# A change to a kernel

A Trainium2 kernel in raw Bass. Each change is traced through the code before it is run; then its result is given, and at the end why.

## The inputs

From the reference program:

~~~python
D_MODEL = 1024
BATCH = 1
SEQ = 512
DEPTH = 2
N_MIXERS = 2
MEM_LEN = 256
EPS = 1e-6
A_HEADS = 12
A_KV_HEADS = 2
A_HEAD_DIM = 64
WINDOW = 128
BLOCK = 128
N_BUCKETS = 32
MAX_DISTANCE = 128
B_QK_HEADS = 3
B_V_HEADS = 6
B_HEAD_DIM = 128
B_CONV = 4
CHUNK = 64
X_HEADS = 4
X_HEAD_DIM = 64
D_FF = 2816
FFN_CONV = 3
A_Q = A_HEADS * A_HEAD_DIM
A_KV = A_KV_HEADS * A_HEAD_DIM
X_Q = X_HEADS * X_HEAD_DIM
B_QK = B_QK_HEADS * B_HEAD_DIM
B_V = B_V_HEADS * B_HEAD_DIM
B_QKV = 2 * B_QK + B_V
IN_A = A_Q + 2 * A_KV + X_Q
IN_B = B_QKV + B_V + 2 * B_V_HEADS + X_Q
MIX_WIDTH = A_Q + X_Q
N_A_LAYERS = (DEPTH + 1) // 2
N_B_LAYERS = DEPTH // 2
kernel_name = "hybrid_swa_sink_deltanet_memxattn_convglu"
_drawn_inputs = setup_inputs
def setup_inputs(seed: int = 0) -> dict:
    key = jax.random.key(seed)
    ks = jax.random.split(key, 24)
    f32 = jnp.float32
    def dense(k, shape, fan_in):
        return jax.random.normal(k, shape, f32) * (fan_in ** -0.5)
    def gain(k, shape):
        return 1.0 + 0.02 * jax.random.normal(k, shape, f32)
    dt = jnp.exp(jax.random.uniform(ks[13], (N_B_LAYERS, B_V_HEADS), f32,
                                    math.log(1e-3), math.log(1e-1)))
    return {
        'x': jax.random.normal(ks[0], (BATCH, SEQ, D_MODEL), f32),
        'mem': jax.random.normal(ks[1], (BATCH, MEM_LEN, D_MODEL), f32),
        'rel_bias': 0.5 * jax.random.normal(ks[2], (N_BUCKETS, A_HEADS), f32),
        'norm_mix_g': gain(ks[3], (DEPTH, D_MODEL)),
        'norm_mem_g': gain(ks[4], (DEPTH, D_MODEL)),
        'w_mem_kv': dense(ks[5], (DEPTH, D_MODEL, 2 * X_Q), D_MODEL),
        'w_out': dense(ks[6], (DEPTH, MIX_WIDTH, D_MODEL), MIX_WIDTH),
        'w_in_a': dense(ks[7], (N_A_LAYERS, D_MODEL, IN_A), D_MODEL),
        'sinks_a': 0.5 * jax.random.normal(ks[8], (N_A_LAYERS, A_HEADS), f32),
        'w_in_b': dense(ks[9], (N_B_LAYERS, D_MODEL, IN_B), D_MODEL),
        'conv_qkv_b': dense(ks[10], (N_B_LAYERS, B_CONV, B_QKV), B_CONV),
        'a_log_b': jnp.log(jax.random.uniform(ks[11], (N_B_LAYERS, B_V_HEADS), f32, 1.0, 16.0)),
        'dt_bias_b': dt + jnp.log(-jnp.expm1(-dt)),
        'out_norm_g_b': gain(ks[12], (N_B_LAYERS, B_HEAD_DIM)),
        'norm_ffn_g': gain(ks[14], (DEPTH, D_MODEL)),
        'w_gate_up': dense(ks[15], (DEPTH, D_MODEL, 2 * D_FF), D_MODEL),
        'ffn_conv_w': dense(ks[16], (DEPTH, FFN_CONV, D_FF), FFN_CONV),
        'ffn_conv_b': 0.02 * jax.random.normal(ks[17], (DEPTH, D_FF), f32),
        'w_down': dense(ks[18], (DEPTH, D_FF, D_MODEL), D_FF),
        'final_norm_g': gain(ks[19], (D_MODEL,)),
    }
def setup_inputs(seed=0):
    import zlib
    import numpy as np
    out = dict(_drawn_inputs(seed))
    spreads = {}
    factors = {'norm_mix_g': 3.614,
     'norm_mem_g': 8.0,
     'sinks_a': 8.0,
     'out_norm_g_b': 23.719,
     'ffn_conv_b': 11.119,
     'final_norm_g': 8.057,
     'norm_ffn_g': 7.537}
    for name, (base, spread) in spreads.items():
        noise = np.random.default_rng([zlib.crc32(name.encode()), seed]).standard_normal(out[name].shape)
        drawn = base * np.exp(spread * noise) if base else spread * noise
        out[name] = jnp.asarray(drawn.astype(out[name].dtype))
    for name, factor in factors.items():
        out[name] = (out[name] * factor).astype(out[name].dtype)
    return out
~~~

## The kernel

This version passes the check below. Parts that the changes do not touch are left out, as marked.

~~~python
import math
from contextlib import ExitStack
import concourse.bass as bass
import concourse.mybir as mybir
# ... lines 5 to 10 stand in the diff
P = 128
D_MODEL, SEQ, MEM, D_FF = 1024, 512, 256, 2816
KD = D_MODEL // P
NB = SEQ // P
MT = MEM // P
FT = D_FF // P
EPS = 1e-6
A_HEADS, A_KV, DH = 12, 2, 64
# ... lines 19 to 21 left out
QKH, VH, DK = 3, 6, 128
B_TAPS, F_TAPS = 4, 3
NQKV = 2 * QKH + VH
LEVELS = 7
# ... lines 26 to 29 left out
DOWN_AT = [sum(DOWN_K[:i]) for i in range(4)]
# ... lines 31 to 39 left out
IDENT, ONES, TRI, CAUSAL, FLIP, LEVEL0 = range(6)
# ... lines 41 to 57 left out
def program(nc, xT, memT, params, consts, rel_bias, onehot, w_mem, w_in_a, w_in_b, w_ba, w_out, w_gu,
            w_dn, outT):
    ctx = ExitStack()
    with ctx:
        def sb(name, shape, dt=F32, at=None):
            return (at or ctx).enter_context(nc.sbuf_tensor(name, shape, dt))
        def psum(name):
            return ctx.enter_context(nc.psum_tensor(name, [P, 512], F32))
        def sem(name):
            return ctx.enter_context(nc.semaphore(name))
        h = sb("h", [P, KD, SEQ])
        with ExitStack() as at:
            decay, amat, tmat, attn = (sb(x, [P, VH, P], at=at) for x in ("decay", "amat", "tmat", "attn"))
            zneg, umat, attn_t = (sb(x, [P, 2, VH, P], at=at) for x in ("zneg", "umat", "attn_t"))
# ... lines 72 to 75 left out
        xh = sb("xh", [P, KD, SEQ], F32R)
        xl = sb("xl", [P, KD, SEQ], F32R)
# ... lines 78 to 81 left out
        ssq = sb("ssq", [P, SEQ])
        rinv = sb("rinv", [P, SEQ])
        raw = sb("raw", [P, RAW, KD * P])
# ... lines 85 to 92 stand in the diff
        mem_k = sb("mem_k", [P, 2, MT, MEM])
        mem_v = sb("mem_v", [P, 2, MT, 2 * P])
        ident, ones = con[:, IDENT, :], con[:, ONES, :]
        def col(name, i=0, n=1):
            a = COL[name] + i
            return par[:, a:a + n] if isinstance(a, int) else par[:, bass.ts(a, 1)]
# ... lines 99 to 110 left out
        with ExitStack() as at:
# ... lines 112 to 119 left out
            bias = sb("bias", [P, A_HEADS, 2 * P], at=at)
# ... lines 121 to 127 left out
        with ExitStack() as at:
# ... lines 129 to 131 left out
            qkv = sb("qkv", [P, NQKV, SEQ], at=at)
            with ExitStack() as early:
                craw = sb("craw", [P, 2, SEQ + 3], at=early)
                cacc = sb("cacc", [P, 2, SEQ], at=early)
# ... lines 136 to 142 stand in the diff
        concat = {0: (ch0, cl0), 1: (ch1, cl1)}
        softmax_bufs = {0: (s0, pt0, small0), 1: (s1, pt1, small1)}
        MAXI, NEG, TOTAL, INV, SINK_D, SINK_E = range(6)
        LOGIT, ABS, EXP_ABS, EXP_B, EXP_A, LN, BETA, SOFT, NEG_G, GC, EXP_GC, NBE = range(12)
        banks = [psum(f"bank{i}") for i in range(8)]
        gemm_out = banks[0:2]
        score_banks = [banks[2:4], banks[0:2]]
# ... lines 150 to 155 stand in the diff
        slab_done = sem("slab_done")
        tile_out = sem("tile_out")
        sq_ready, sq_summed = sem("sq_ready"), sem("sq_summed")
        x_hi, x_lo = sem("x_hi"), sem("x_lo")
        stat_sum, stat_root, r_ready = sem("stat_sum"), sem("stat_root"), sem("r_ready")
        mem_sq, mem_sum, mem_stat, mem_root = (sem(x) for x in ("mem_sq", "mem_sum", "mem_stat", "mem_root"))
        mem_norm, mem_hi, mem_lo = sem("mem_norm"), sem("mem_hi"), sem("mem_lo")
        bias_mm, bias_row, bias_out, bias_in = (sem(x) for x in ("bias_mm", "bias_row", "bias_out", "bias_in"))
        bias_set = sem("bias_set")
        eps_set, v_turned, v_tok = sem("eps_set"), sem("v_turned"), sem("v_tok")
        sc_ready, max_ready, p_ready, pn_ready = (sem(x) for x in ("sc_ready", "max_ready", "p_ready", "pn_ready"))
        tp_ready, pt_ready, ov_ready = sem("tp_ready"), sem("pt_ready"), sem("ov_ready")
# ... lines 168 to 174 stand in the diff
        bias_rows = nc.dram_tensor("bias_rows", [A_HEADS, BIAS_PAD], F32, kind="Internal").ap()
        def gain(e, m):
            name = ("mix_g", "ffn_g", "mix_g", "ffn_g", "fin_g")[e]
# ... lines 178 to 185 left out
        L2 = range(2 * QKH)
        LV = range(1, LEVELS)
# ... lines 188 to 203 stand in the diff
            "act": {2: ["delta"], 3: ["square"], 5: ["norm ln", "norm inverse"], 6: ["hi"]},
            "dve": {1: ["R"], 4: ["state"], 6: ["out", "gated", "lo"]},
            "pool": {}}
        AFTER_FIRST = {"pe": 1, "act": 0, "dve": 3, "pool": 1}
        def exists(name, lv, c):
            return not (name in ("kS", "R") and c == 0 or name == "state" and c == NB - 1
                        or name in ("ZT", "T") and lv == LEVELS - 1)
# ... lines 211 to 222 stand in the diff
                NUMBER[who, x] = n + 1
        told = dict.fromkeys(ENGINE_STEP, 0)
        def step(who, name, c, ins):
            told[who] += 1
            assert told[who] == NUMBER[who, (name, c)], (who, name, c)
            ins.then_inc(ENGINE_STEP[who], 1)
        def after(eng, who, name, c=None):
            eng.wait_ge(ENGINE_STEP[who], NUMBER[who, (name, c)])
        def flat(t):
            return t.rearrange("p a t -> p (a t)")
        def third(bank):
            return bank[:, 0:3 * P].rearrange("p (a t) -> p a t", a=3)
        def heads(hf):
            return slice(3 * hf, 3 * hf + 3)
# ... lines 237 to 268 left out
        def _(sp):
# ... lines 270 to 288 left out
            sp.dma_start(con[:], consts).then_inc(par_in, 16)
# ... lines 290 to 309 left out
        def _(pool):
# ... lines 311 to 333 left out
        def _(act):
# ... lines 335 to 346 left out
            def root(e):
# ... lines 348 to 361 left out
            def attention(layer):
# ... lines 363 to 365 left out
                for t in range(n + 3):
                    if 2 <= t < n + 2:
                        u = t - 2
                        kind, b, _ = groups[layer][u]
# ... lines 370 to 389 left out
                    if t >= 3:
# ... lines 391 to 394 left out
                        act.activation(ch[:, first:first + 2, b * P:(b + 1) * P],
                                       mixed[u % 2][:, 0:2 * P].rearrange("p (a q) -> p a q", a=2),
                                       ACT.Copy).then_inc(c_hi, 1)
            def mixer(layer):
                name = f"gu{layer}"
                g0, f0 = TILE0[name], layer * FT
                def post(j, i):
                    q, f = j // 2, 2 * i + j // 2
                    if j % 2 == 0:
                        act.wait_ge(tile_out, g0 + j + 1 + 4 * i)
                        act.activation(gacc[:, q, :], graw[:, q, 0:SEQ], ACT.Identity,
                                       bias=col("bias_f", f + f0),
                                       scale=col("conv_f", f + layer * F_TAPS * FT)).then_inc(tap0, 1)
                        act.wait_ge(conv_ready, CONV0[name] + q + 1 + 2 * i)
                        act.activation(gsil[:, q, :], gacc[:, q, :], ACT.Silu).then_inc(silu_ready, 1)
                    else:
                        act.wait_ge(a_ready, f0 + q + 1 + 2 * i)
                        act.activation(row(ah, f), gup[:, q, :], ACT.Copy).then_inc(a_hi, 1)
                slab_steps(act, name, cut_hi, post)
            def deltanet():
                squares = [decay, amat, tmat, attn, umat[:, 0], umat[:, 1]]
# ... lines 416 to 463 stand in the diff
                        after(act, "pe", "delta", c)
                        for hf in HALF:
                            ins = act.activation(flat(delta[:, heads(hf), :]), banks[5 + hf][:, 0:3 * P], ACT.Copy)
# ... lines 467 to 472 left out
                    elif lv == 5:
                        after(act, "pe", "norm", c)
                        for hf in HALF:
                            ins = act.activation(flat(osq[:, heads(hf), :]), banks[5 + hf][:, 0:3 * P], ACT.Ln,
                                                 bias=eps[:], scale=1.0 / DK)
                        step("act", "norm ln", c, ins)
                        after(act, "act", "norm ln", c)
                        step("act", "norm inverse", c, act.activation(osq[:], osq[:], ACT.Exp, scale=-0.5))
# ... lines 481 to 490 stand in the diff
            act.activation(m_sq[:], mT[:], ACT.Square).then_inc(mem_sq, 1)
            cut_hi(0)
# ... lines 493 to 497 left out
            for layer in range(2):
                act.wait_ge(mem_norm, layer + 1)
                act.activation(mh[:, layer], mn[:, layer], ACT.Copy).then_inc(mem_hi, 1)
# ... lines 501 to 513 left out
            def conv_post(k, i):
                act.wait_ge(tile_out, TILE0["in1"] + k + 1 + 4 * i)
                act.activation(cacc[:, k % 2, :], craw[:, k % 2, 0:SEQ], ACT.Copy,
                               scale=col("conv_b", 4 * i + k)).then_inc(tap0, 1)
                act.wait_ge(conv_ready, CONV0["in1"] + k + 1 + 4 * i)
                act.activation(row(qkv, 4 * i + k), cacc[:, k % 2, :], ACT.Silu).then_inc(silu_ready, 1)
            n0 = SLAB0["in1"]
            with act.Fori(0, NQKV // 4) as i:
                for j in range(4):
                    cut_hi(n0 + j + CUT, 4 * i)
# ... lines 524 to 536 stand in the diff
            root(3)
# ... lines 538 to 541 left out
        def _(dve):
            steps = [0]
            def then_wait(ins):
                steps[0] += 1
                ins.then_inc(v_step, 1)
                dve.wait_ge(v_step, steps[0])
            def cut_lo(n, more=0):
                dve.wait_ge(hi_cut, n + 1 + more)
                w = slab_k(n) * P
                dve.tensor_tensor(wl[:, n % CUT, :w], raw[:, n % RAW, :w], wh[:, n % CUT, :w].bitcast(F32),
                                  ALU.subtract).then_inc(lo_cut, 1)
            def sum_and_lo(e, m):
                dve.wait_ge(sq_ready, KD * e + 1 + m)
                dve.tensor_tensor(ssq[:], ssq[:], sq[:], ALU.add).then_inc(sq_summed, 1)
# ... lines 556 to 560 left out
            def inverse_rms(e):
                dve.wait_ge(stat_root, e + 1)
                dve.reciprocal(rinv[:], rms[:]).then_inc(r_ready, 1)
                dve.wait_ge(r_ready, e + 1)
            def residual(name, e):
                n0, g0 = SLAB0[name], TILE0[name]
                then_wait(dve.memset(ssq[:], 0.0))
# ... lines 568 to 570 left out
                def add(j, i):
# ... lines 572 to 601 left out
            def attention(layer):
# ... lines 603 to 605 left out
                for t in range(n + 3):
                    if t < n:
# ... lines 608 to 613 left out
                        if kind == "self":
# ... lines 615 to 620 left out
                            then_wait(ins)
                            then_wait(dve.tensor_scalar(sm[:, NEG, :], sm[:, MAXI, :], -1.0, None, ALU.mult))
# ... lines 623 to 626 left out
                        else:
# ... lines 628 to 631 left out
                            then_wait(ins)
                            dve.tensor_scalar(sm[:, NEG, :], sm[:, MAXI, :], -1.0, None, ALU.mult)\
                               .then_inc(max_ready, 1)
                    if 1 <= t <= n:
# ... lines 636 to 640 left out
                        if kind == "self":
                            then_wait(dve.tensor_tensor(sm[:, SINK_D, :], sm[:, TOTAL, :], sm[:, SINK_E, :], ALU.add))
                            total = SINK_D
                        then_wait(dve.reciprocal(sm[:, INV, :], sm[:, total, :]))
# ... lines 645 to 648 left out
                    if t >= 3:
# ... lines 650 to 653 left out
                        dve.tensor_tensor(cl[:, first:first + 2, q],
                                          mixed[(t - 3) % 2][:, 0:2 * P].rearrange("p (a q) -> p a q", a=2),
                                          ch[:, first:first + 2, q].bitcast(F32), ALU.subtract).then_inc(c_lo, 1)
            def mixer(layer):
                name = f"gu{layer}"
                f0 = layer * FT
                then_wait(dve.memset(graw[:, :, 0:F_TAPS - 1], 0.0))
                def take_tile(j, i):
                    take(name, j, i, graw[:, j // 2, F_TAPS - 1:] if j % 2 == 0 else gup[:, j // 2, :])
                def post(j, i):
# ... lines 664 to 668 left out
                    else:
                        dve.wait_ge(tile_out, TILE0[name] + j + 1 + 4 * i)
                        dve.wait_ge(silu_ready, CONV0[name] + q + 1 + 2 * i)
                        dve.tensor_tensor(gup[:, q, :], gsil[:, q, :], gup[:, q, :], ALU.mult).then_inc(a_ready, 1)
# ... lines 673 to 676 left out
                slab_steps(dve, name, cut_lo, post, take_tile)
# ... lines 678 to 694 stand in the diff
                after(dve, "act", "gate ln")
                then_wait(dve.scalar_tensor_tensor(out=gate[:, SOFT], in0=gate[:, LOGIT], scalar=0.0,
                                                   in1=gate[:, LN], op0=ALU.max, op1=ALU.add))
                ea = gate[:, EXP_A, 0, :].unsqueeze(1).to_broadcast([P, NB, VH])
                step("dve", "g", None, dve.tensor_tensor(gate[:, NEG_G], gate[:, SOFT], ea, ALU.mult))
# ... lines 700 to 705 stand in the diff
                after(dve, "dve", "nbe")
# ... lines 707 to 742 stand in the diff
                        .to_broadcast([P, VH, P // 2 // 2 ** lv, 2 ** lv])
# ... lines 744 to 754 left out
                def recur(lv, c):
                    s2, t = c % 2, slice(c * P, (c + 1) * P)
# ... lines 757 to 774 left out
                    elif lv == 6:
# ... lines 776 to 782 left out
                        step("dve", "gated", c, dve.tensor_tensor(og[:], og[:], zt[:, 0:VH, t], ALU.mult))
# ... lines 784 to 795 stand in the diff
            then_wait(dve.memset(brow[:], -BIG))
            dve.wait_ge(mem_sq, 1)
            then_wait(dve.tensor_tensor(m_ss[:], m_sq[:, 0, :], m_sq[:, 1, :], ALU.add))
            for k in range(2, KD):
                ins = dve.tensor_tensor(m_ss[:], m_ss[:], m_sq[:, k, :], ALU.add)
                then_wait(ins) if k < KD - 1 else ins.then_inc(mem_sum, 1)
# ... lines 802 to 805 left out
            then_wait(dve.reciprocal(m_rms[:], m_rms[:]))
# ... lines 807 to 818 left out
            then_wait(dve.memset(ssq[:], 0.0))
            dve.wait_ge(x_in, 16)
            for k in range(8):
                layer, part = k // 4, k % 4
                dve.wait_ge(slab_done, k + 1)
                bank = gemm_out[k % 2]
# ... lines 825 to 827 left out
                else:
                    dve.tensor_copy(mem_v[:, layer, :, (part - 2) * P:(part - 1) * P],
                                    bank[:, 0:MT * P].rearrange("p (a d) -> p a d", a=MT)).then_inc(tile_out, 1)
# ... lines 831 to 839 left out
            then_wait(dve.tensor_scalar(pa[:, 0, :], pa[:, 0, :], DH ** -0.5, None, ALU.mult))
            dve.wait_ge(v_turned, 1)
            dve.tensor_copy(vtok[:].rearrange("p b d -> p (b d)"), turned[0][:]).then_inc(v_tok, 1)
# ... lines 843 to 853 left out
            then_wait(dve.memset(craw[:, :, 0:B_TAPS - 1], 0.0))
# ... lines 855 to 862 left out
                    conv_post(j, i)
# ... lines 864 to 877 stand in the diff
            residual("out1", 3)
# ... lines 879 to 882 left out
            for m in range(KD):
                dve.scalar_tensor_tensor(out=h[:, m, :], in0=h[:, m, :], scalar=gain(4, m), in1=rinv[:],
                                         op0=ALU.mult, op1=ALU.mult).then_inc(out_ready, 1)
        @block.tensor
        def _(pe):
# ... lines 888 to 909 left out
            def down(layer):
                n0, g0 = SLAB0[f"dn{layer}"], TILE0[f"dn{layer}"]
                pe.wait_ge(a_lo, FT * (layer + 1))
                with pe.Fori(0, KD // 2) as i:
                    for j in range(8):
                        if j % 4 == 0:
                            pe.wait_ge(tile_out, g0 + j // 4 - 1 + 2 * i)
                        slab(n0 + j, 8 * i, gemm_out[(g0 + j // 4) % 2][:], of(ah, al), first=j % 4 == 0,
                             last=j % 4 == 3, k0=DOWN_AT[j % 4])
            def norm(e):
# ... lines 920 to 922 left out
                pe.matmul(stats[:], ones, ssq[:], start=True, stop=True).then_inc(stat_sum, 1)
            def attention(layer):
# ... lines 925 to 927 left out
                for t in range(n + 3):
# ... lines 929 to 956 left out
                    if t >= 3:
# ... lines 958 to 977 left out
                                                    p[:, kc, 2 * half + a, :], start=kc == 0, stop=kc == 1)
# ... lines 979 to 995 stand in the diff
                    after(pe, "act", f"l2 square {j}")
                    sq_of = flat(squares[j][:] if j < 4 else squares[j])[:, 0:SEQ]
                    step("pe", f"l2 {j}", None, pe.matmul(banks[j][:], ones, sq_of, start=True, stop=True))
                after(pe, "dve", "g")
                step("pe", "cumsum", None, pe.matmul(stats[:, 128:128 + NB * VH], con[:, TRI, :],
# ... lines 1001 to 1022 stand in the diff
                    if c > 1:
                        after(pe, "dve", "out", c - 2)
# ... lines 1025 to 1050 stand in the diff
                        after(pe, "dve", f"T {lv - 1}", c)
                    for v in range(VH):
# ... lines 1053 to 1055 left out
                    if lv < LEVELS - 1:
                        for v in range(VH):
                            ins = pe.matmul(out(banks[2], v), zneg[:, lv % 2, v, :], blocks(tmat[:, v, :], lv, 0),
                                            start=True, stop=True)
                        step("pe", f"ZT {lv}", c, ins)
                def recur(lv, c):
                    s2, t = c % 2, slice(c * P, (c + 1) * P)
                    if lv == 1 and c:
                        after(pe, "dve", "state", c - 1)
                        after(pe, "dve", "out", c - 1)
                        for v in range(VH):
                            ins = pe.matmul(tile(banks[3 + v // 3], v % 3), qkv[:, QKH + v // 2, t], state[:, v, :],
# ... lines 1068 to 1091 left out
                    elif lv == 5:
                        if c < NB - 1:
                            after(pe, "dve", "state", c)
                        after(pe, "act", "square", c)
                        for hf in HALF:
# ... lines 1097 to 1102 stand in the diff
                    for lv in LV:
                        between = lambda: recur(lv, c - 1) if c else None
# ... lines 1105 to 1113 left out
            pe.matmul(stats[:, 0:MEM], ones, m_ss[:], start=True, stop=True).then_inc(mem_stat, 1)
            pe.wait_ge(rel_in, 32)
            pe.matmul(mixed[0][0:A_HEADS, 0:WINDOW], relb[:], oneh[:], start=True, stop=True).then_inc(bias_mm, 1)
            for k in range(8):
# ... lines 1118 to 1122 left out
                bank = gemm_out[k % 2]
# ... lines 1124 to 1152 left out
            norm(1)
            products("gu0", of(xh, xl))
# ... lines 1155 to 1163 stand in the diff
            norm(3)
            products("gu1", of(xh, xl))
# ... lines 1166 to 1188 left out
    for lv in range(1, LEVELS):
# ... lines 1190 to 1241 left out
~~~

## The check

Each version is built for the chip and then run in the instruction-level simulator with its race detector on. The run must end, and the outputs must be finite and agree with the reference within bounds. A version can fail by a data race, a semaphore race, a deadlock, NaN or inf, wrong values, a read of memory that it has not written, or a refusal by the build. The simulator fills memory that was never written with NaN and refuses most reads of bytes that still belong to an earlier tile.

## Change 1, to the kernel above

~~~diff
--- before.py
+++ after.py
@@ -5,6 +5,7 @@
 import numpy as np
 F32 = mybir.dt.float32
 F32R = mybir.dt.float32r
+BF16 = mybir.dt.bfloat16
 ACT = mybir.ActivationFunctionType
 ALU = mybir.AluOpType
 AX = mybir.AxisListType
@@ -85,8 +86,7 @@
         wh = sb("wh", [P, CUT, KD * P], F32R)
         wl = sb("wl", [P, CUT, KD * P], F32R)
         wba = sb("wba", [P, KD, 2 * VH])
-        wbah = sb("wbah", [P, KD, 2 * VH], F32R)
-        wbal = sb("wbal", [P, KD, 2 * VH], F32R)
+        wbag = sb("wbag", [P, KD, 2 * VH])
         par = sb("par", [P, NPAR])
         con = sb("con", [P, NCONST, P])
         eps = sb("eps", [P, 1])
@@ -136,7 +136,6 @@
             gate = sb("gate", [P, 12, NB, VH], at=at)
             tail = sb("tail", [P, 2, VH], at=at)
             ba = sb("ba", [P, NB, 2 * VH], at=at)
-            rtok = sb("rtok", [P, 2, NB], at=at)
             last = sb("last", [P, 2, VH], at=at)
             state, delta = (sb(x, [P, VH, P], at=at) for x in ("state", "delta"))
             qdec, vbeta, ktail = (sb(x, [P, 2, VH, P], at=at) for x in ("qdec", "vbeta", "ktail"))
@@ -150,6 +149,8 @@
         turned = banks[4:6]
         mixed = banks[6:8]
         stats = banks[7]
+        NEGCUM = (banks[7], banks[2])
+        WAIT_U, WAIT_T0, WAIT_Z = 2, 8, 3
         par_in, x_in, mem_in, rel_in, ba_in = (sem(x) for x in ("par_in", "x_in", "mem_in", "rel_in", "ba_in"))
         w_in = [sem(f"w_in{i}") for i in range(RAW)]
         hi_cut, lo_cut = sem("hi_cut"), sem("lo_cut")
@@ -168,7 +169,7 @@
         c_hi, c_lo = sem("c_hi"), sem("c_lo")
         tap0, conv_ready, silu_ready = sem("tap0"), sem("conv_ready"), sem("silu_ready")
         a_ready, a_hi, a_lo = sem("a_ready"), sem("a_hi"), sem("a_lo")
-        ba_hi, ba_lo = sem("ba_hi"), sem("ba_lo")
+        ba_gain = sem("ba_gain")
         d_pe, d_act, d_dve, d_pool = sem("d_pe"), sem("d_act"), sem("d_dve"), sem("d_pool")
         v_step, tap_step = sem("v_step"), sem("tap_step")
         out_ready, out_sent = sem("out_ready"), sem("out_sent")
@@ -188,16 +189,18 @@
         HALF = range(2)
         ENGINE_STEP = {"pe": d_pe, "act": d_act, "dve": d_dve, "pool": d_pool}
         BEFORE = {
-            "pe": ["ba"] + [f"l2 {j}" for j in L2] + ["cumsum"],
-            "act": (["silu z", "ba root"] + [f"l2 {x} {j}" for x in ("square", "ln", "inverse") for j in L2]
-                    + ["gate abs", "gate exp", "gate ln", "exp cumsum"]),
-            "dve": ["ba scaled"] + [f"l2 {j}" for j in L2] + ["gate in", "beta", "g", "cumsum", "nbe"],
+            "pe": ["ba", "ba turned"] + [f"l2 {j}" for j in L2] + ["cumsum"],
+            "act": (["silu z", "gate abs", "gate exp"] + [f"l2 square {j}" for j in L2] + ["gate ln"]
+                    + [f"l2 {x} {j}" for x in ("ln", "inverse") for j in L2] + ["exp cumsum"]),
+            "dve": ["ba scaled", "ba", "gate in", "beta", "g", "cumsum"] + [f"l2 {j}" for j in L2] + ["NG", "nbe"],
             "pool": []}
         PREPARE = {
-            "pe": ["negcum", "kk", "qk", "k turned", "v turned", "attn turned", "T turned"],
-            "act": ["decay", "grow", "last", "tail", "ktail", "attnT", "U0"],
-            "dve": ["NG", "log decay", "tail", "A", "attn", "vbeta", "T0"],
+            "pe": ["kk", "qk", "k turned", "v turned", "T turned", "attn turned"],
+            "act": ["ktail", "U0", "attnT"],
+            "dve": ["A", "T0", "attn", "vbeta"],
             "pool": ["qdec"]}
+        AHEAD = {"pe": {6: ["negcum"]}, "act": {6: ["decay", "grow", "last", "tail"]},
+                 "dve": {5: ["NG"], 6: ["log decay", "tail"]}, "pool": {}}
         LEVEL = {"pe": ["Z", "UZ", "ZT"], "act": [], "dve": ["z", "U", "T"], "pool": ["clear"]}
         RECUR = {
             "pe": {1: ["kS"], 2: ["delta"], 3: ["out"], 4: ["state"], 5: ["norm"]},
@@ -211,12 +214,15 @@
         NUMBER = {}
         for who in ENGINE_STEP:
             names = [(x, None) for x in BEFORE[who]]
+            names = [(x, 0 if x == "NG" else None) for x, _ in names]
+            names += [(x, 0) for x in AHEAD[who].get(LEVELS - 1, [])]
             for c in range(NB + 1):
                 names += [(x, c) for x in PREPARE[who] if c < NB]
                 for lv in LV:
                     level = [(f"{x} {lv}", c) for x in LEVEL[who] if c < NB and exists(x, lv, c)]
                     cut_at = AFTER_FIRST[who]
                     names += level[:cut_at]
+                    names += [(x, c + 1) for x in AHEAD[who].get(lv, []) if c + 1 < NB]
                     names += [(x, c - 1) for x in RECUR[who].get(lv, []) if c and exists(x, None, c - 1)]
                     names += level[cut_at:]
             for n, x in enumerate(names):
@@ -416,48 +422,45 @@
                 sq_of = lambda j: flat(squares[j][:] if j < 4 else squares[j])[:, 0:SEQ]
                 for j in L2:
                     step("act", f"l2 square {j}", None, act.activation(sq_of(j), qkv[:, j, :], ACT.Square))
+                step("act", "gate ln", None, act.activation(gate[:, LN], gate[:, EXP_ABS], ACT.Ln, bias=ones[:, 0:1]))
                 for j in L2:
                     after(act, "pe", f"l2 {j}")
                     step("act", f"l2 ln {j}", None, act.activation(sq_of(j), banks[j][:], ACT.Ln, bias=eps[:]))
                 for j in L2:
                     after(act, "act", f"l2 ln {j}")
                     step("act", f"l2 inverse {j}", None, act.activation(sq_of(j), sq_of(j), ACT.Exp, scale=-0.5))
-                after(act, "dve", "gate in")
-                step("act", "gate abs", None, act.activation(gate[:, ABS], gate[:, LOGIT], ACT.Abs))
-                after(act, "act", "gate abs")
-                act.activation(gate[:, EXP_ABS], gate[:, ABS], ACT.Exp, scale=-1.0)
-                act.activation(gate[:, EXP_A, 0, :], col("a_log", 0, VH), ACT.Exp)
-                step("act", "gate exp", None, act.activation(gate[:, EXP_B], ba[:, :, 0:VH], ACT.Exp, scale=-1.0))
-                after(act, "act", "gate exp")
-                step("act", "gate ln", None, act.activation(gate[:, LN], gate[:, EXP_ABS], ACT.Ln, bias=ones[:, 0:1]))
                 after(act, "dve", "cumsum")
                 step("act", "exp cumsum", None, act.activation(gate[:, EXP_GC], gate[:, GC], ACT.Exp))
-                def prepare(c):
+                def ahead(lv, c):
+                    if lv < LEVELS - 1:
+                        return
                     s2 = c % 2
                     after(act, "dve", "log decay", c)
                     step("act", "decay", c, act.activation(decay[:], decay[:], ACT.Exp))
                     after(act, "dve", "tail", c)
-                    for hf in HALF:
-                        ins = act.activation(flat(qdec[:, s2, heads(hf), :]), banks[hf][:, 0:3 * P], ACT.Exp, scale=-1.0)
+                    for hf, bank in enumerate(NEGCUM):
+                        ins = act.activation(flat(qdec[:, s2, heads(hf), :]), bank[:, 0:3 * P], ACT.Exp, scale=-1.0)
                     step("act", "grow", c, ins)
-                    for hf in HALF:
-                        ins = act.activation(last[:, s2, heads(hf)], third(banks[hf])[:, :, P - 1], ACT.Exp, scale=-1.0)
+                    for hf, bank in enumerate(NEGCUM):
+                        ins = act.activation(last[:, s2, heads(hf)], third(bank)[:, :, P - 1], ACT.Exp, scale=-1.0)
                     step("act", "last", c, ins)
                     step("act", "tail", c, act.activation(tail[:, 1, :], tail[:, 0, :], ACT.Exp, scale=-1.0))
+                def prepare(c):
+                    s2 = c % 2
                     after(act, "act", "tail", c)
                     after(act, "pe", "k turned", c)
                     for v in range(VH):
                         ins = act.activation(ktail[:, s2, v, :], banks[5][:, (v // 2) * P:(v // 2 + 1) * P],
                                              ACT.Copy, scale=tail[:, 1, v:v + 1])
                     step("act", "ktail", c, ins)
+                    after(act, "pe", "T turned", c)
+                    for hf in HALF:
+                        ins = act.activation(flat(umat[:, s2, heads(hf), :]), banks[hf][:, 0:3 * P], ACT.Copy)
+                    step("act", "U0", c, ins)
                     after(act, "pe", "attn turned", c)
-                    for hf in HALF:
-                        ins = act.activation(flat(attn_t[:, s2, heads(hf), :]), banks[hf][:, 0:3 * P], ACT.Copy)
+                    for hf, bank in enumerate(NEGCUM):
+                        ins = act.activation(flat(attn_t[:, s2, heads(hf), :]), bank[:, 0:3 * P], ACT.Copy)
                     step("act", "attnT", c, ins)
-                    after(act, "pe", "T turned", c)
-                    for hf, bank in enumerate((banks[2], banks[7])):
-                        ins = act.activation(flat(umat[:, s2, heads(hf), :]), bank[:, 0:3 * P], ACT.Copy)
-                    step("act", "U0", c, ins)
                 def recur(lv, c):
                     t = slice(c * P, (c + 1) * P)
                     if lv == 2:
@@ -481,10 +484,13 @@
                     elif lv == 6:
                         after(act, "dve", "gated", c)
                         step("act", "hi", c, act.activation(ch1[:, 0:VH, t], og[:], ACT.Copy))
+                ahead(LEVELS - 1, 0)
                 for c in range(NB + 1):
                     if c < NB:
                         prepare(c)
                     for lv in LV:
+                        if c + 1 < NB:
+                            ahead(lv, c + 1)
                         if c:
                             recur(lv, c - 1)
             act.wait_ge(mem_in, 16)
@@ -524,13 +530,14 @@
                     conv_post(j, i)
             for k in range(NQKV, 20):
                 cut_hi(n0 + k + CUT)
-            act.wait_ge(ba_in, 16)
-            act.activation(wbah[:], wba[:], ACT.Copy).then_inc(ba_hi, 1)
             act.wait_ge(tile_out, TILE0["out1"])
             step("act", "silu z", None, act.activation(zt[:, 0:VH, :], zt[:, 0:VH, :], ACT.Silu))
-            after(act, "pe", "ba")
-            step("act", "ba root", None, act.activation(rtok[:, 0, :], stats[:, 64:64 + NB], ACT.Sqrt,
-                                                        bias=eps[:], scale=1.0 / D_MODEL))
+            after(act, "dve", "gate in")
+            step("act", "gate abs", None, act.activation(gate[:, ABS], gate[:, LOGIT], ACT.Abs))
+            after(act, "act", "gate abs")
+            act.activation(gate[:, EXP_ABS], gate[:, ABS], ACT.Exp, scale=-1.0)
+            act.activation(gate[:, EXP_A, 0, :], col("a_log", 0, VH), ACT.Exp)
+            step("act", "gate exp", None, act.activation(gate[:, EXP_B], ba[:, :, 0:VH], ACT.Exp, scale=-1.0))
             attention(1)
             deltanet()
             residual("out1", 3)
@@ -678,17 +685,6 @@
             def deltanet():
                 tokens = lambda t: t.unsqueeze(2).to_broadcast([P, NB, VH])
                 inverses = [decay, amat, tmat, attn, umat[:, 0], umat[:, 1]]
-                for j in L2:
-                    r = flat(inverses[j][:] if j < 4 else inverses[j])[:, 0:SEQ]
-                    after(dve, "act", f"l2 inverse {j}")
-                    if j < QKH:
-                        ins = dve.scalar_tensor_tensor(out=qkv[:, j, :], in0=qkv[:, j, :], scalar=DK ** -0.5,
-                                                       in1=r, op0=ALU.mult, op1=ALU.mult)
-                    else:
-                        ins = dve.tensor_tensor(qkv[:, j, :], qkv[:, j, :], r, ALU.mult)
-                    step("dve", f"l2 {j}", None, ins)
-                dt = col("dt_bias", 0, VH).unsqueeze(1).to_broadcast([P, NB, VH])
-                step("dve", "gate in", None, dve.tensor_tensor(gate[:, LOGIT], ba[:, :, VH:], dt, ALU.add))
                 after(dve, "act", "gate exp")
                 then_wait(dve.tensor_scalar(gate[:, BETA], gate[:, EXP_B], 1.0, None, ALU.add))
                 step("dve", "beta", None, dve.reciprocal(gate[:, BETA], gate[:, BETA]))
@@ -700,6 +696,35 @@
                 after(dve, "pe", "cumsum")
                 step("dve", "cumsum", None, dve.tensor_scalar(
                     gate[:, GC].rearrange("p c v -> p (c v)"), stats[:, 128:128 + NB * VH], -1.0, None, ALU.mult))
+                for j in L2:
+                    r = flat(inverses[j][:] if j < 4 else inverses[j])[:, 0:SEQ]
+                    after(dve, "act", f"l2 inverse {j}")
+                    if j < QKH:
+                        ins = dve.scalar_tensor_tensor(out=qkv[:, j, :], in0=qkv[:, j, :], scalar=DK ** -0.5,
+                                                       in1=r, op0=ALU.mult, op1=ALU.mult)
+                    else:
+                        ins = dve.tensor_tensor(qkv[:, j, :], qkv[:, j, :], r, ALU.mult)
+                    step("dve", f"l2 {j}", None, ins)
+                def ahead(lv, c):
+                    if lv == LEVELS - 2:
+                        for v in range(VH):
+                            ins = dve.tensor_scalar(attn[:, v, :], con[:, TRI, :], gate[:, NEG_G, c, v:v + 1],
+                                                    None, ALU.mult)
+                        step("dve", "NG", c, ins)
+                    if lv < LEVELS - 1:
+                        return
+                    after(dve, "pe", "negcum", c)
+                    for v in range(VH):
+                        ins = dve.scalar_tensor_tensor(
+                            out=decay[:, v, :], in0=NEGCUM[v // 3][:, (v % 3) * P:(v % 3 + 1) * P],
+                            scalar=gate[:, GC, c, v:v + 1], in1=con[:, CAUSAL, :], op0=ALU.add, op1=ALU.add)
+                    step("dve", "log decay", c, ins)
+                    for hf, bank in enumerate(NEGCUM):
+                        ins = dve.tensor_tensor(tail[:, 0, heads(hf)], third(bank)[:, :, P - 1],
+                                                gate[:, GC, c, heads(hf)], ALU.add)
+                    step("dve", "tail", c, ins)
+                after(dve, "dve", f"l2 {2 * QKH - 1}")
+                ahead(LEVELS - 2, 0)
                 after(dve, "act", "exp cumsum")
                 step("dve", "nbe", None, dve.scalar_tensor_tensor(
                     out=gate[:, NBE], in0=gate[:, BETA], scalar=-1.0, in1=gate[:, EXP_GC], op0=ALU.mult, op1=ALU.mult))
@@ -707,36 +732,23 @@
                 def prepare(c):
                     s2 = c % 2
                     beta = gate[:, BETA, c, :].unsqueeze(2)
-                    for v in range(VH):
-                        ins = dve.tensor_scalar(attn[:, v, :], con[:, TRI, :], gate[:, NEG_G, c, v:v + 1], None, ALU.mult)
-                    step("dve", "NG", c, ins)
-                    after(dve, "pe", "negcum", c)
-                    for v in range(VH):
-                        ins = dve.scalar_tensor_tensor(
-                            out=decay[:, v, :], in0=banks[v // 3][:, (v % 3) * P:(v % 3 + 1) * P],
-                            scalar=gate[:, GC, c, v:v + 1], in1=con[:, CAUSAL, :], op0=ALU.add, op1=ALU.add)
-                    step("dve", "log decay", c, ins)
-                    for hf in HALF:
-                        ins = dve.tensor_tensor(tail[:, 0, heads(hf)], third(banks[hf])[:, :, P - 1],
-                                                gate[:, GC, c, heads(hf)], ALU.add)
-                    step("dve", "tail", c, ins)
                     after(dve, "act", "decay", c)
                     then_wait(dve.tensor_tensor(amat[:], decay[:], beta.to_broadcast([P, VH, P]), ALU.mult))
                     after(dve, "pe", "qk", c)
                     pair = lambda x: x[:].rearrange("p (j e) t -> p j e t", e=2)
                     both = lambda bank: third(bank).unsqueeze(2).to_broadcast([P, 3, 2, P])
-                    step("dve", "A", c, dve.tensor_tensor(pair(amat), both(banks[2]), pair(amat), ALU.mult))
-                    step("dve", "attn", c, dve.tensor_tensor(pair(attn), both(banks[7]), pair(decay), ALU.mult))
+                    step("dve", "A", c, dve.tensor_tensor(pair(amat), both(banks[0]), pair(amat), ALU.mult))
+                    m0 = con[:, LEVEL0, :].unsqueeze(1).to_broadcast([P, VH, P])
+                    idb = ident.unsqueeze(1).to_broadcast([P, VH, P])
+                    after(dve, "dve", "A", c)
+                    then_wait(dve.tensor_tensor(tmat[:], amat[:], m0, ALU.mult))
+                    step("dve", "T0", c, dve.tensor_tensor(tmat[:], idb, tmat[:], ALU.subtract))
+                    step("dve", "attn", c, dve.tensor_tensor(pair(attn), both(banks[1]), pair(decay), ALU.mult))
                     after(dve, "pe", "v turned", c)
                     for hf in HALF:
                         ins = dve.tensor_tensor(vbeta[:, s2, heads(hf), :], third(banks[3 + hf]),
                                                 gate[:, BETA, c, heads(hf)].unsqueeze(2).to_broadcast([P, 3, P]), ALU.mult)
                     step("dve", "vbeta", c, ins)
-                    after(dve, "dve", "A", c)
-                    m0 = con[:, LEVEL0, :].unsqueeze(1).to_broadcast([P, VH, P])
-                    idb = ident.unsqueeze(1).to_broadcast([P, VH, P])
-                    then_wait(dve.tensor_tensor(tmat[:], amat[:], m0, ALU.mult))
-                    step("dve", "T0", c, dve.tensor_tensor(tmat[:], idb, tmat[:], ALU.subtract))
                 def level(lv, c):
                     above = con[:, ABOVE + (lv - 1) // 2, (lv - 1) % 2 * (P // 2):((lv - 1) % 2 + 1) * (P // 2)]
                     above = above.rearrange("p (n b) -> p n b", b=2 ** lv).unsqueeze(1)\
@@ -784,12 +796,15 @@
                         after(dve, "act", "hi", c)
                         step("dve", "lo", c, dve.tensor_tensor(cl1[:, 0:VH, t], og[:], ch1[:, 0:VH, t].bitcast(F32),
                                                                ALU.subtract))
+                ahead(LEVELS - 1, 0)
                 for c in range(NB + 1):
                     if c < NB:
                         prepare(c)
                     for lv in LV:
                         if c < NB:
                             level(lv, c)
+                        if c + 1 < NB:
+                            ahead(lv, c + 1)
                         if c:
                             recur(lv, c - 1)
             dve.memset(eps[:], EPS).then_inc(eps_set, 1)
@@ -864,14 +879,17 @@
             for k in range(NQKV, 20):
                 take("in1", k, 0, zt[:, k - NQKV, :])
                 cut_lo(SLAB0["in1"] + k + CUT)
-            dve.wait_ge(ba_hi, 1)
-            dve.tensor_tensor(wbal[:], wba[:], wbah[:].bitcast(F32), ALU.subtract).then_inc(ba_lo, 1)
-            after(dve, "act", "ba root")
-            then_wait(dve.reciprocal(rtok[:, 1, :], rtok[:, 0, :]))
-            for b in range(NB):
-                ins = dve.tensor_scalar(ba[:, b, :], stats[:, 2 * VH * b:2 * VH * (b + 1)],
-                                        rtok[:, 1, b:b + 1], None, ALU.mult)
-            step("dve", "ba scaled", None, ins)
+            dve.wait_ge(ba_in, 16)
+            dve.tensor_tensor(wbag[:], wba[:], col("mix_g", KD, KD).unsqueeze(2).to_broadcast([P, KD, 2 * VH]),
+                              ALU.mult).then_inc(ba_gain, 1)
+            after(dve, "pe", "ba")
+            step("dve", "ba scaled", None, dve.tensor_tensor(craw[0:2 * VH, 0, 0:SEQ], stats[0:2 * VH, :],
+                                                             rinv[0:2 * VH, :], ALU.mult))
+            after(dve, "pe", "ba turned")
+            step("dve", "ba", None, dve.tensor_copy(ba[:], banks[6][:, 0:NB * 2 * VH].rearrange("p (b v) -> p b v", b=NB)))
+            after(dve, "dve", "ba")
+            dt = col("dt_bias", 0, VH).unsqueeze(1).to_broadcast([P, NB, VH])
+            step("dve", "gate in", None, dve.tensor_tensor(gate[:, LOGIT], ba[:, :, VH:], dt, ALU.add))
             attention(1)
             deltanet()
             after(dve, "dve", "lo", NB - 1)
@@ -979,17 +997,19 @@
                         ins.then_inc(ov_ready, 1)
                 pe.wait_ge(c_lo, g0 + n)
             def gates():
-                pe.wait_ge(ba_lo, 1)
+                pe.wait_ge(ba_gain, 1)
+                for k in range(KD):
+                    ins = pe.matmul(stats[0:2 * VH, :], wbag[:, k, :], h[:, k, :], start=k == 0, stop=k == KD - 1)
+                step("pe", "ba", None, ins)
+                after(pe, "dve", "ba scaled")
                 for b in range(NB):
-                    t, o = slice(b * P, (b + 1) * P), stats[:, 2 * VH * b:2 * VH * (b + 1)]
-                    for k in range(KD):
-                        pe.matmul(o, xh[:, k, t], wbah[:, k, :], start=k == 0, stop=False)
-                        pe.matmul(o, xl[:, k, t], wbah[:, k, :], start=False, stop=False)
-                        pe.matmul(o, xh[:, k, t], wbal[:, k, :], start=False, stop=k == KD - 1)
-                for b in range(NB):
-                    ins = pe.matmul(stats[:, 64 + b:65 + b], ssq[:, b * P:(b + 1) * P], ones[:, 0:1],
-                                    start=True, stop=True)
-                step("pe", "ba", None, ins)
+                    ins = pe.transpose(banks[6][:, 2 * VH * b:2 * VH * (b + 1)], craw[0:2 * VH, 0, b * P:(b + 1) * P],
+                                       ident[0:2 * VH, 0:2 * VH])
+                step("pe", "ba turned", None, ins)
+            def keep_clock(bank, n):
+                for _ in range(n):
+                    pe.matmul(bank[:], con[:, ONES, 0:P // 2].bitcast(BF16),
+                              con[:, 0:2, :].rearrange("p a t -> p (a t)").bitcast(BF16), start=True, stop=True)
             def deltanet():
                 squares = [decay, amat, tmat, attn, umat[:, 0], umat[:, 1]]
                 for j in L2:
@@ -1001,22 +1021,24 @@
                                                      gate[:, NEG_G].rearrange("p c v -> p (c v)"), start=True, stop=True))
                 def tile(bank, v):
                     return bank[:, v * P:(v + 1) * P]
+                def ahead(c):
+                    after(pe, "dve", "NG", c)
+                    for hf, bank in enumerate(NEGCUM):
+                        ins = pe.matmul(bank[:, 0:3 * P], ones, flat(attn[:, heads(hf), :]), start=True, stop=True)
+                    step("pe", "negcum", c, ins)
                 def prepare(c):
                     t = slice(c * P, (c + 1) * P)
-                    after(pe, "dve", "NG", c)
-                    for hf in HALF:
-                        ins = pe.matmul(banks[hf][:, 0:3 * P], ones, flat(attn[:, heads(hf), :]), start=True, stop=True)
-                    step("pe", "negcum", c, ins)
-                    after(pe, "dve", f"l2 {2 * QKH - 1}")
-                    for j in range(QKH):
-                        ins = pe.matmul(tile(banks[2], j), qkv[:, QKH + j, t], qkv[:, QKH + j, t], start=True, stop=True)
-                    step("pe", "kk", c, ins)
-                    after(pe, "dve", "cumsum")
-                    for j in range(QKH):
-                        ins = pe.matmul(tile(banks[7], j), qkv[:, j, t], qkv[:, QKH + j, t], start=True, stop=True)
-                    step("pe", "qk", c, ins)
                     if c > 1:
                         after(pe, "act", "norm ln", c - 2)
+                    keep_clock(banks[6], WAIT_U)
+                    if c:
+                        after(pe, "dve", f"U {LEVELS - 1}", c - 1)
+                    for j in range(QKH):
+                        ins = pe.matmul(tile(banks[0], j), qkv[:, QKH + j, t], qkv[:, QKH + j, t], start=True, stop=True)
+                    step("pe", "kk", c, ins)
+                    for j in range(QKH):
+                        ins = pe.matmul(tile(banks[1], j), qkv[:, j, t], qkv[:, QKH + j, t], start=True, stop=True)
+                    step("pe", "qk", c, ins)
                     for j in range(QKH):
                         ins = pe.transpose(tile(banks[5], j), qkv[:, QKH + j, t], ident)
                     step("pe", "k turned", c, ins)
@@ -1025,26 +1047,34 @@
                     for v in range(VH):
                         ins = pe.transpose(tile(banks[3 + v // 3], v % 3), qkv[:, 2 * QKH + v, t], ident)
                     step("pe", "v turned", c, ins)
+                    keep_clock(banks[6], WAIT_T0)
+                    after(pe, "dve", "T0", c)
                     after(pe, "dve", "attn", c)
+                    for v in range(VH):
+                        ins = pe.transpose(tile(banks[v // 3], v % 3), tmat[:, v, :], ident)
+                    step("pe", "T turned", c, ins)
                     after(pe, "act", "last", c)
                     for v in range(VH):
-                        ins = pe.transpose(tile(banks[v // 3], v % 3), attn[:, v, :], ident)
+                        ins = pe.transpose(tile(NEGCUM[v // 3], v % 3), attn[:, v, :], ident)
                     step("pe", "attn turned", c, ins)
-                    after(pe, "dve", "T0", c)
-                    for v in range(VH):
-                        ins = pe.transpose(tile((banks[2], banks[7])[v // 3], v % 3), tmat[:, v, :], ident)
-                    step("pe", "T turned", c, ins)
                     after(pe, "act", "U0", c)
                 def level(lv, c, between):
                     half = slice(0, P // 2)
                     out = lambda bank, v: bank[:, v * P // 2:(v + 1) * P // 2]\
                         .rearrange("p (n b) -> p n b", b=2 ** lv)
                     if lv > 1:
+                        keep_clock(banks[7], WAIT_U)
                         after(pe, "dve", f"U {lv - 1}", c)
                     for v in range(VH):
                         ins = pe.matmul(out(banks[0], v), amat[:, v, :], blocks(umat[:, c % 2, v, :], lv, 1),
                                         start=True, stop=True)
                     step("pe", f"Z {lv}", c, ins)
+                    if lv == 1:
+                        after(pe, "act", "attnT", c)
+                    if lv == LEVELS - 1 and c + 1 < NB:
+                        ahead(c + 1)
+                    else:
+                        keep_clock(banks[7], WAIT_Z)
                     between()
                     after(pe, "dve", f"z {lv}", c)
                     if lv > 1:
@@ -1097,6 +1127,7 @@
                             ins = pe.matmul(banks[5 + hf][:, 0:3 * P], ones, flat(osq[:, heads(hf), :]),
                                             start=True, stop=True)
                         step("pe", "norm", c, ins)
+                ahead(0)
                 for c in range(NB + 1):
                     if c < NB:
                         prepare(c)
@@ -1155,9 +1186,8 @@
             down(0)
             norm(2)
             products("in1", of(xh, xl))
+            gates()
             pe.wait_ge(tile_out, TILE0["out1"])
-            gates()
-            after(pe, "dve", "ba scaled")
             attention(1)
             deltanet()
             products("out1", of(ch1, cl1))
~~~

### Trace

1. The diff, hunk by hunk.
 - `BF16` is added. `wbah`/`wbal` (768 bytes per partition each) become one `wbag`, and `rtok` goes. SBUF use falls.
 - `NEGCUM = (banks[7], banks[2])` and three WAIT constants appear. `ba_hi`/`ba_lo` become `ba_gain`.
 - `BEFORE`, `PREPARE`, the new `AHEAD` and the numbering loop change.
 - ACT: gate Abs/Exp move ahead of `attention(1)`, "gate ln" moves after the l2 squares, `ahead` is split from `prepare`, and U0 and attnT swap banks (0,1 against 7,2).
 - DVE: l2 moves after cumsum, NG/log decay/tail become `ahead`, A/attn read banks 0,1, and T0 moves earlier. The gate products go through `craw` and banks[6].
 - PE: `gates` is rewritten, `keep_clock` writes banks 6 or 7, `ahead` is added, and `prepare`/`level` waits change.

2. Do the numbers match the issue order?
 - PE issues ba, ba turned, l2 0..5, cumsum, negcum 0. The table is `BEFORE` followed by `AHEAD["pe"][6]` at c=0, which agrees.
 - DVE issues ba scaled, ba, gate in, beta, g, cumsum, l2 0..5, (NG,0), nbe, log decay 0, tail 0. The remap `0 if x == "NG"` gives the key (NG,0).
 - ACT issues silu z, gate abs, gate exp, squares, gate ln, lns, inverses, exp cumsum, decay..tail 0, which agrees.
 - At level 6, PE issues Z, negcum c+1, recur, UZ, and `AFTER_FIRST` is 1. DVE has z, U, T, then ahead, then recur, with 3. ACT has ahead then recur, with 0. At c=3 the guard `c + 1 < NB` drops ahead on both sides. The asserts hold.

3. `wbag`. DVE waits `ba_in` 16 and multiplies `wba` [P,8,24] by `col("mix_g", KD, KD)` [P,8,1] broadcast. That is layer 1's gain, the one `gain(2, m)` names for this norm. PE waits `ba_gain`, then multiplies by `h`, giving [24,512] in one bank. DVE scales by `rinv[0:24]`, which is equal on all partitions because it comes from a ones matmul. The old code scaled token rows by the same statistic. `h` is next rewritten by `residual("out1", 3)`, after this read.

4. Does `craw` still exist? It lies in the `early` scope, and `gate`, `tail` and `ba` are allocated after that scope closes, so their bytes may alias it. `craw[0:24, 0, 0:512]` covers 2048 bytes; gate (1152), tail (48) and ba (384) would fall inside. "ba scaled" writes craw, and PE transposes it after `after(pe, "dve", "ba scaled")`. DVE writes `ba` only after `after(dve, "pe", "ba turned")`, gate LOGIT later, and ACT's gate writes follow "gate in". The bytes are written under the name that reads them, and overwritten only after the read.

5. Banks 6 and 7 around `gates`. The removed wait `after(pe, "dve", "ba scaled")` now sits inside `gates`. Can attention write banks[6] (`mixed[0]`) before DVE copies it into `ba`? DVE waits its own "ba" before entering `attention(1)`, and PE's output product depends on DVE's softmax for that group. Its exact waits are left out, but the data dependence passes through DVE. The transposes are [24,128] to [128,24] with `ident[0:24, 0:24]`, fp32 into 96 columns: legal.

6. "gate ln" lost its own wait on "gate exp". Is EXP_ABS complete? The EXP_ABS write precedes ACT's attention probabilities. Those feed DVE, then PE, and ACT copies `mixed` only after PE's result. That round trip orders it; the individual wait lines are left out. On the DVE side, `after(dve, "act", "gate exp")` stays before BETA.

7. The lost wait before kk on l2 5. `ahead(0)` on PE waits NG 0, which DVE issues after `after(dve, "dve", f"l2 {2 * QKH - 1}")`; kk 0 follows. NG 0 also follows the cumsum read of banks[7] and, through the inverses, ACT's read of banks[2]. Negcum 0 may overwrite both.

8. Steady state for banks 0 and 1. At c=1, PE waits "U 6" of c=0, and DVE by then has read Z and UZ. kk goes to bank 0 and qk to bank 1. T turned waits T0 and attn, so both DVE reads are done. Z 1 overwrites bank 0 only after U0, ACT's read.

9. Banks 7 and 2.
 - attn turned waits ACT "last", itself behind log decay, DVE tail and grow: all readers of negcum.
 - Level 1 issues Z, waits attnT, then `keep_clock(banks[7], WAIT_Z)` and later ZT into bank 2. ACT's read is finished.
 - Levels 2 to 6 write bank 7 with no reader alive.
 - Does negcum c+1 overwrite ZT 5 in bank 2 before T 5 reads it? Z 6 waits only on U 5. But `ahead` waits NG c+1, numbered after T 5 on DVE, whose count cannot be reached without T 5's increment. This closes.
 - After negcum, no keep_clock on bank 7 follows in level 6; the next `prepare` uses banks[6].

10. `keep_clock(banks[6], …)`. At c=0, bank 6 was last read by attention, closed by `c_lo`. At c=1 no recurrence has run. At c=2 and 3 it stands behind "norm ln" c-2, whose product waits DVE state. The printed delta and norm use banks 5 and 6; state's banks are left out.

11. Buffers written early for c+1.
 - `attn` by NG at level 5: attn turned c precedes Z 1, which DVE has waited on.
 - `decay`: its chunk c readers on DVE come before NG c+1, which PE waits on before negcum c+1, and DVE waits negcum c+1 before log decay c+1.
 - `qdec`/`last` of parity c+1 were used by chunk c-1 at recur 3 and 4. ACT waits log decay c+1, behind negcum c+1 on PE and state c-1 on DVE.
 - `tail[:, 0]`: ACT's tail c precedes U0 c, which PE waited on before Z 1.

12. Can the engines wait in a circle? At level 6 ACT waits DVE tail, DVE waits negcum, and PE waits NG from level 5, which DVE issues before it needs PE's level 6. PE's prepare needs norm ln, which ACT issues at level 5, and U 6, which needs z 6 and UZ 6. No cycle appears.

13. `keep_clock` operands. `con[:, ONES, 0:64]` as BF16 is [128,128]; two planes are [128,512], giving one 2 KiB fp32 bank. Viewed as bf16, 1.0 is a 0 and a 1, so all is finite, and both operands are 2-byte. A bitcast that changes element size is not used elsewhere in the printed code; its last dimension must double for the shapes to match.

14. Weighing. No fault is found. The riskiest new access is negcum c+1 into bank 2 over ZT 5, closed by `after(pe, "dve", "NG", c)`. The residual risks are the size-changing bitcast and the unseen lines. The forecast is that it passes.

Verdict before the run: it passes the check (chance of passing: 84 in 100).

### Result

The version failed with a data race.

~~~text
PsumBankConflict: PSUM bank conflict (core 0): PE WRITE(bank3) and the earlier DVE READ(bank3) both use PSUM bank 3, partitions 0-31, and nothing orders them: the earlier instruction is DVE instruction #837 and engine PE is only synchronized with DVE instructions through #836.
Prior Instruction I-3194 : DVE TensorTensor wait:S[d_pe]>=66 out=[dt.float32@vbeta_set:[[1536, 128], [1, 384]]] in=[dt.float32@bank3_set:[[512, 128], [1, 384]], dt.float32@gate_set+156:[[288, 128], [1, 3], [0, 128]]] op=AluOpType.mult 
Current Instruction I-5712 :  PE Matmult wait:S[d_dve]>=66 out=[dt.float32@bank3_set:[[512, 128], [1, 128]]] in=[dt.float32@state_set:[[768, 128], [1, 128]], dt.float32@qkv_set+1664:[[6144, 128], [1, 128]]] start_tensor_calc=True stop_tensor_calc=True tile_size=(128, 128) tile_position=(0, 0) 
~~~

## Trying a fix

The earlier instruction, waiting `d_pe` >= 66, is DVE's first "vbeta" half for c=2: 66 is "v turned" 2, and `gate_set+156` is BETA of chunk 2. PE's waits `d_dve` >= 66, "out" 0; `qkv_set+1664` is key head 0 of chunk 1, so it is "kS" 1, issued by `between()` at level 1 of chunk 2. Both use bank 3.
Recounted, DVE numbers A 69, T0 70, attn 71, vbeta 72. Formerly T0 followed vbeta, so PE's T0 wait covered it; the change put T0 first, and the attn wait stops one step short. "U0" and "attnT" do not depend on vbeta either. Chunk 3, and bank 4, share the gap.
A wait on vbeta must precede "kS"; beside the "attnT" wait it leaves the earlier T turned and Z 1 alone.

~~~diff
--- before.py
+++ after.py
@@ -1072,4 +1072,5 @@
                     if lv == 1:
                         after(pe, "act", "attnT", c)
+                        after(pe, "dve", "vbeta", c)
                     if lv == LEVELS - 1 and c + 1 < NB:
                         ahead(c + 1)
~~~

The wait reaches 72 at c=2, which the second vbeta half raises, so both banks 3 and 4 are read before "kS" writes them. No step is added, so every number stays. DVE's vbeta needs only "v turned" and earlier work, all issued by PE before this wait, so no circle forms. Remaining risk lies in later chunks and unprinted lines, including Pool's, whose races or values the first error may have hidden. Chance of passing: 86 in 100.

The patched version passed the check.

The run confirms that ordering PE behind "vbeta" removes the conflict and that no further fault shows; the patched version was not run on a chip. The patch cures the fault. It gives up the overlap of the level-1 `keep_clock` with "vbeta", also in chunks 0 and 1, where level 1 issues no "kS". The attn wait in `prepare` could name "vbeta" instead, but that would hold back "T turned".

## Why change 1 failed

The deciding rule, that two engines' accesses to one PSUM bank and quadrant must be ordered, comes from the message and the Trainium skill's PSUM page.

A chip can be harmed (not run). That page says TensorE and VectorE accessing one bank and quadrant at once raise `PSUM_COLLISION` and can return wrong data; a write landing before the read would also replace the values.

The trace in hindsight. No step visited banks 3 and 4. Step 1 noted that "T0 moves earlier" and step 8 used "T turned waits T0 and attn, so both DVE reads are done", which holds for banks 0 and 1 only. What else the old T0 wait had covered was never listed.

The printed code showed it: the new `PREPARE` has `["A", "T0", "attn", "vbeta"]`, and no printed PE wait between "v turned" and the level-1 `between()` names "vbeta" or a later DVE step. A hand run of loop c=1 alone misses it, because `if lv == 1 and c:` skips the matmul for chunk 0; loop c=2 meets it.

Step 2 was also loose: at level 6 `exists` drops "T", so DVE has z and U only. The numbers still agree. Steps 1, 3, 4 and 5 also took `2 * VH` as 24, while `VH` is 6 and it is 12: `wbah` and `wbal` are 384 bytes per partition each, `ba` is 192, the gate product is [12,512] and the transposes fill 48 columns. No conclusion in those steps turns on it. Step 14's "No fault is found" falls with the omission.

To carry over. When a step moves earlier on its engine, list every earlier read or write that a wait on that step used to cover, in SBUF by bytes and in PSUM by bank and quadrant, and find what now orders each before the next conflicting access of another engine. Run the loop to the first trip on which that access exists.
